# A change to a kernel

A Trainium2 kernel in raw Bass for eight cores. Each change is traced through the code before it is run; then its result is given, and at the end why.

## The inputs

From the reference program:

~~~python
D_MODEL = 1024
BATCH = 8
SEQ = 2048
DEPTH = 2
N_MIXERS = 2
GMLP_CHUNK = 128
GMLP_WIDTH = 2 * D_MODEL
GMLP_GROUPS = 8
GMLP_GROUP_DIM = GMLP_WIDTH // GMLP_GROUPS
N_HEADS = 8
HEAD_DIM = D_MODEL // N_HEADS
MOBA_BLOCK = 256
MOBA_TOPK = 3
MOBA_QCHUNK = 16
ROPE_THETA = 10000.0
D_FF = 2816
CONV_WIDTH = 3
EPS = 1e-6
NEG_INF = -1e30
N_A_LAYERS = (DEPTH + 1) // 2
N_B_LAYERS = DEPTH // 2
def setup_inputs(seed: int = 0) -> dict:
    key = jax.random.key(seed)
    ks = jax.random.split(key, 16)
    f32 = jnp.float32
    nrm = lambda k, shape, s: jax.random.normal(k, shape, f32) * s
    return {
        "x": nrm(ks[0], (BATCH, SEQ, D_MODEL), 1.0),
        "mix_norm": 1.0 + nrm(ks[1], (DEPTH, D_MODEL), 0.05),
        "a_w_in": nrm(ks[2], (N_A_LAYERS, D_MODEL, 2 * GMLP_WIDTH), D_MODEL ** -0.5),
        "a_v_gain": 1.0 + nrm(ks[3], (N_A_LAYERS, GMLP_WIDTH), 0.05),
        "a_w_s": nrm(ks[4], (N_A_LAYERS, GMLP_GROUPS, GMLP_CHUNK, GMLP_CHUNK), GMLP_CHUNK ** -0.5),
        "a_b_s": 1.0 + nrm(ks[5], (N_A_LAYERS, GMLP_GROUPS, GMLP_CHUNK), 0.1),
        "a_w_out": nrm(ks[6], (N_A_LAYERS, GMLP_WIDTH, D_MODEL), GMLP_WIDTH ** -0.5),
        "b_w_qkv": nrm(ks[7], (N_B_LAYERS, D_MODEL, 3 * D_MODEL), D_MODEL ** -0.5),
        "b_w_o": nrm(ks[8], (N_B_LAYERS, D_MODEL, D_MODEL), D_MODEL ** -0.5),
        "ffn_norm": 1.0 + nrm(ks[9], (DEPTH, D_MODEL), 0.05),
        "ffn_w_up": nrm(ks[10], (DEPTH, D_MODEL, 2 * D_FF), D_MODEL ** -0.5),
        "ffn_conv_w": nrm(ks[11], (DEPTH, CONV_WIDTH, 2 * D_FF), CONV_WIDTH ** -0.5),
        "ffn_conv_b": nrm(ks[12], (DEPTH, 2 * D_FF), 0.02),
        "ffn_w_down": nrm(ks[13], (DEPTH, D_FF, D_MODEL), D_FF ** -0.5),
        "final_norm": 1.0 + nrm(ks[14], (D_MODEL,), 0.05),
    }
~~~

## The kernel

This version passes the check below. Parts that the changes do not touch are left out, as marked.

~~~python
import numpy as np
import concourse.bass as bass
import concourse.mybir as mybir
from concourse.bass_utils import run_bass_kernel_spmd
F32 = mybir.dt.float32
BF16 = mybir.dt.bfloat16
I32 = mybir.dt.int32
AF = mybir.ActivationFunctionType
ALU = mybir.AluOpType
AX = mybir.AxisListType
D = 1024
SEQ = 2048
# ... lines 13 to 16 left out
BIG = 3.0e38
SLOTS = 4
# ... lines 19 to 55 left out
class Signal:
    def __init__(self, nc, name, steps, by=1):
        self.sem = nc.alloc_semaphore(name)
        self.at = {step: by * (n + 1) for n, step in enumerate(steps)}
        self.last = by * len(self.at)
NORMS = (0, 2, 1, 3, 4)
HALVES = range(2)
# ... lines 63 to 74 stand in the diff
SQ_SLOT = {k: n % 4 for n, k in enumerate(k for k in SQ if k[0] != 3)}
SQ_BEFORE = {k: m for m, k in zip([k for k in SQ if k[0] != 3], [k for k in SQ if k[0] != 3][4:])}
for _tt in TILES:
    for _c in CHUNKS:
# ... lines 79 to 81 left out
NT = [(g, tt) for g in NORMS for tt in TILES]
# ... lines 83 to 90 left out
STEPS = [(t, n) for t in TILES for n in range(2 * t + 2)]
NS = len(STEPS)
# ... lines 93 to 100 stand in the diff
ROPES = sorted(ROPE, key=ROPE.get)
def first_col(t, n):
# ... lines 103 to 107 left out
def chunks_in(h, i):
    if h == 7:
        return []
    first = i + sum(STEPS[k][1] == 0 for k in range(i))
    return [first, first + 1] if STEPS[i][1] == 0 else [first]
# ... lines 113 to 115 left out
def extras_in(h, i):
# ... lines 117 to 122 left out
        x.append(("out", h, 0))
    if i == 8:
# ... lines 125 to 131 stand in the diff
    if h == 7 and i in OUT_IN_LAST:
        tt, a, b = OUT_IN_LAST[i]
        x += [("wo", 1, tt, dc) for dc in range(a, b)]
    if h == 7 and i in (9, 15):
        x.append(("stat", 0 if i == 9 else 1))
    return x
def extras_behind(h):
    if h % 4 != 3:
        return []
# ... lines 141 to 158 stand in the diff
def bank_done_before(h, i):
    t, n = STEPS[i]
# ... lines 161 to 170 left out
def slab_order():
    seq = []
    for half in HALVES:
# ... lines 174 to 181 left out
    for h in HEADS:
# ... lines 183 to 188 left out
def build_nc():
    nc = bass.Bass("TRN2", target_bir_lowering=False)
# ... lines 191 to 199 left out
    def alloc(name, shape, dt, at=None):
        n = 2 if dt == BF16 else 4
        for s_ in shape[1:]:
            n *= s_
        off = sb_off[0] if at is None else at
        off = (off + 63) // 64 * 64
        assert off + n <= SB_LIMIT, (name, off, n)
        t = nc.alloc_sbuf_tensor_at(name, list(shape), dt, offset=off)
        if at is None:
            sb_off[0] = off + n
        return t
    hT = alloc("hT", [128, 8, SEQ], F32)
    yT = alloc("yT", [128, 8, SEQ], BF16)
# ... lines 213 to 217 left out
    wsb_at = (sb_off[0] + 63) // 64 * 64
# ... lines 219 to 223 left out
    km32 = alloc("km32", [128, 8], F32)
    kmb = alloc("kmb", [128, 8], BF16)
# ... lines 226 to 258 left out
    qT, kT, vh = [], [], []
    set_at = sb_off[0]
    for s_ in range(2):
        qT.append(alloc("qT%d" % s_, [128, SEQ], BF16))
        kT.append(alloc("kT%d" % s_, [128, SEQ], BF16))
# ... lines 264 to 270 stand in the diff
    sb_off[0] = conv_at
    kf = alloc("kf", [128, 640], F32, at=conv_at)
    pT = [alloc("pT%d" % i, [128, 2, 512], BF16) for i in range(2)] + [pT2]
    r1 = alloc("r1", [128, 2, 512], F32)
# ... lines 275 to 278 left out
    mrep3.append(alloc("mrep3_1", [128, 3, 512], BF16))
    late = cst_at + 4 * C_WS
# ... lines 281 to 287 stand in the diff
    negb = alloc("negb", [128, 8, 8], F32, at=small_at + 512)
    elig = alloc("elig", [128, 8, 8], BF16, at=small_at + 768)
    nm = alloc("nm", [128, 8, 8], BF16, at=small_at + 896)
# ... lines 291 to 298 left out
    def sig(name, steps, by=1):
        return Signal(nc, name, steps, by)
    SLABS = slab_order()
    SLAB_AT = {key: i for i, key in enumerate(SLABS)}
# ... lines 303 to 313 left out
    iota_done = sig("iota_done", ["io_f", "pcol", "tpos", "cm", "blk"])
# ... lines 315 to 317 left out
    masks_set = sig("masks_set", ["cm", "elig", "negb", "ones_v0", "ones_v1"])
    table = sig("table", ["freq", "sin", "cos"])
    sq_act = sig("sq_act", [k for k in SQ if act_squares(*k)])
    sq_dve = sig("sq_dve", [k for k in SQ if not act_squares(*k)])
# ... lines 322 to 329 stand in the diff
    WO = [(half, dc, tt) for half in HALVES for dc, tt in WO_ORDER[half]]
    v_mm, v_gelu, v_sq = sig("v_mm", VB), sig("v_gelu", VB), sig("v_sq", VB)
    ssq_zero, ss_sum, rv_sqrt, rv_ok = (sig(n, HALVES) for n in ("ssq_zero", "ss_sum", "rv_sqrt", "rv_ok"))
    v_scaled = sig("v_scaled", [(half, ch) for half in HALVES for ch in CHUNKS])
# ... lines 334 to 337 left out
    DN_ORDER = [[(dc, tt) for dc in CHUNKS for tt in TILES], tile_by_tile(TILES)]
# ... lines 339 to 345 left out
    HU = [(h, u) for h in HEADS for u in units_of(h)]
    ST = [(h, i) for h in HEADS for i in range(NS)]
    OB = [(h, t, x) for h in HEADS for t in TILES for x in range(2)]
    OT = [(h, t) for h in HEADS for t in TILES]
    WB = [(hg, tt, dc) for hg in range(2) for tt in TILES for dc in CHUNKS]
    unit_mm = sig("unit_mm", HU)
# ... lines 352 to 359 stand in the diff
    p_own = sig("p_own", [(h, i) for h, i in ST if STEPS[i][1] >= 2 * STEPS[i][0]])
# ... lines 361 to 365 left out
    for half in HALVES:
# ... lines 367 to 378 left out
    for h in HEADS:
# ... lines 380 to 384 left out
    def wait_h(e, g, tt, c):
        if g == 0:
            e.wait_ge(x_in[tt, c // 4].sem, x_in[tt, c // 4].last)
# ... lines 388 to 393 left out
    def ts(tt):
        return slice(tt * 512, (tt + 1) * 512)
    def gain(g, c):
        return cst[:, C_GAIN + g * 8 + c:C_GAIN + g * 8 + c + 1]
# ... lines 398 to 403 left out
    def bank_of(*user):
        return a_bank[BANK[user]]
    scale = float(128 ** -0.5)
    def pe_sums(e, g, tt, cs):
        bank = bank_of("stat", tt)[:, :] if g == 3 else pb[STAT[g][tt % 2]]
        for c in cs:
            if c == 0 and g == 3:
                pe_take(e, "stat", tt)
            elif c == 0 and tt >= 2:
                e.wait_ge(rs_ln.sem, rs_ln.at[g, tt - 2])
            if act_squares(g, tt, c):
                e.wait_ge(sq_act.sem, sq_act.at[g, tt, c])
            else:
                e.wait_ge(sq_dve.sem, sq_dve.at[g, tt, c])
            if (g, tt, c) == (0, 0, 0):
                e.wait_ge(setup.sem, setup.at["ones"])
# ... lines 420 to 429 stand in the diff
            for kh in range(2):
# ... lines 431 to 434 left out
            for ch in CHUNKS:
                t0, i = half * 1024 + ch * 128, vb * 8 + ch
                if half == 0 and vb == 0 and ch % 4 == 0:
                    pe_sums(e, 0, ch // 4, CHUNKS)
                if half == 0 and vb in (2, 3) and ch == 0:
                    pe_sums(e, 0, vb, CHUNKS)
                if half == 1 and (vb, ch) == (0, 2):
                    pe_sums(e, 2, 0, (7,))
                    pe_sums(e, 2, 1, (7,))
# ... lines 444 to 447 left out
                for k in CHUNKS:
# ... lines 449 to 453 left out
                    mm = e.matmul(pb[i % 6], lhsT=yT[:, k, t0:t0 + 128], rhs=wv[k // 4][:, k % 4, :], start=k == 0, stop=k == 7)
                mm.then_inc(v_mm.sem, 1)
    def pe_gmlp_u(e, half, p):
        fc, tt = p // 2, p % 2
# ... lines 458 to 465 left out
        for k in CHUNKS:
            mm = e.matmul(pb[p % 4], lhsT=wu[:, k, :], rhs=yT[:, k, ts(half * 2 + tt)], start=k == 0, stop=k == 7)
        mm.then_inc(u_mm.sem, 1)
    def pe_gmlp_mix(e, half, q):
        fc, tt = q // 2, q % 2
# ... lines 471 to 483 left out
    def pe_gmlp_out(e, half):
        for m, (dc, tt) in enumerate(WO_ORDER[half]):
# ... lines 486 to 493 left out
            wo = wt[:, 0:2048].rearrange("p (k c) -> p k c", k=16)
# ... lines 495 to 498 left out
            for k in range(16):
                mm = e.matmul(pb[m % 6], lhsT=wo[:, k, :], rhs=uT[:, k, ts(tt)], start=k == 0, stop=k == 15)
            mm.then_inc(wo_mm.sem, 1)
            if half == 0 and dc >= 1:
                pe_sums(e, 2, tt, (dc - 1,))
            if half == 1 and dc >= 4:
                for back, c in SUMS_BEHIND[dc]:
                    if tt >= back:
                        pe_sums(e, 2, 2 + tt - back, (c,))
    def pe_gmlp(e):
        for half in HALVES:
# ... lines 510 to 515 left out
    def pe_ffn(e, l):
        g = 2 + l
        for G in range(2):
            for j in range(11):
# ... lines 520 to 522 left out
                for tt in TILES:
                    n = 4 * j + tt
                    for b, w in enumerate("gu"):
# ... lines 526 to 532 left out
                        for k in CHUNKS:
                            if G == 0 and j == 0 and b == 0:
                                pe_wait_y(e, g, tt, k)
# ... lines 536 to 542 stand in the diff
                    if tt == 0:
                        e.wait_ge(wx_landed[dc - 4].sem, wx_landed[dc - 4].at[l])
# ... lines 545 to 554 left out
                for k in range(11):
                    mm = e.matmul(pb[banks[m % len(banks)]], lhsT=wd[:, k, :], rhs=actT[:, k, ts(tt)], start=k == 0, stop=k == 10)
                mm.then_inc(dn_mm.sem, 1)
                if G == 1 and dc >= 4:
                    for back, c in SUMS_BEHIND[dc]:
                        if tt >= back:
                            pe_sums(e, 1 if l == 0 else 4, tt - back, (c,))
    def pe_take(e, *user):
        before = BEFORE[user]
        if before is None:
            last = DN_ORDER[1][28 + BANK[user]]
            e.wait_ge(dn_add.sem, dn_add.at[(0, 1, *last)])
            return
        what, at = before[0], before[1:]
        if what == "unit" and at[1] < 8:
            e.wait_ge(r1_ok.sem, r1_ok.at[at])
        elif what == "unit":
            e.wait_ge(vh_ok.sem, vh_ok.at[at])
        elif what == "gate":
            e.wait_ge(gate.sem, gate.at[at[0], "gm"])
        elif what == "flip":
            e.wait_ge(mrow_ok.sem, mrow_ok.at[at[0]])
        elif what == "out":
            e.wait_ge(at_ok.sem, at_ok.at[at])
        elif what == "stat":
            e.wait_ge(rs_ln.sem, rs_ln.at[3, at[0]])
# ... lines 581 to 593 stand in the diff
            pe_take(e, "unit", h, u)
        if kind == "v":
            wvh = slab("Wvh%d" % h)[0][:, 0:1024].rearrange("p (k c) -> p k c", k=8)
            for c4 in range(2 * half, 2 * half + 2):
                tch = tt * 4 + c4
                for k in CHUNKS:
                    mm = e.matmul(bank[:, c4 * 128:(c4 + 1) * 128], lhsT=yT[:, k, tch * 128:(tch + 1) * 128], rhs=wvh[:, k, :],
                                  start=k == 0, stop=k == 7)
        else:
            wqk = slab("Wqk%d" % h)[0][:, 0:2048].rearrange("p (k b c) -> p k b c", k=8, b=2)
            for k in range(4 * half, 4 * half + 4):
                if h == 0 and kind == "k":
                    pe_wait_y(e, 1, tt, k)
                mm = e.matmul(bank[:, :], lhsT=wqk[:, k, "qk".index(kind), :], rhs=yT[:, k, ts(tt)], start=k == 0, stop=k == 7)
        if half == 1:
            mm.then_inc(unit_mm.sem, 1)
# ... lines 610 to 615 stand in the diff
        mm.then_inc(gate_mm.sem, 1)
    def pe_flip_mask(e, h):
        pe_take(e, "flip", h)
        e.wait_ge(gate.sem, gate.at[h, "nm"])
        rows = bank_of("flip", h)[0:8, :].bitcast(BF16)
        for a in range(8):
            mm = e.transpose(rows[:, a * 128:(a + 1) * 128], nm[:, a, :], ident[:, :])
        mm.then_inc(flip_mm.sem, 1)
# ... lines 624 to 630 left out
    def pe_wo(e, hg, tt, dc):
        wt, landed, value = slab("Wob%d_%d" % (hg, dc // 4))
        wo = wt[:, (dc % 4) * 512:(dc % 4 + 1) * 512].rearrange("p (k c) -> p k c", k=4)
# ... lines 634 to 637 left out
        pe_take(e, "wo", hg, tt, dc)
        for k in range(4):
            mm = e.matmul(bank_of("wo", hg, tt, dc)[:, :], lhsT=wo[:, k, :], rhs=attnT[:, k, ts(tt)], start=k == 0, stop=k == 3)
        mm.then_inc(wb_mm.sem, 1)
    def pe_extra(e, what, *at):
        if what == "gate":
            pe_gate(e, *at)
        elif what == "flip":
            pe_flip_mask(e, *at)
# ... lines 647 to 660 stand in the diff
            kt = 2 * n + j
            mm = e.matmul(pair[g % 2][:, j, c0:512], lhsT=kT[s][:, kt * 128:(kt + 1) * 128],
                          rhs=qT[s][:, t * 512 + c0:(t + 1) * 512], start=True, stop=True)
        mm.then_inc(score_mm.sem, 1)
    def pe_pv(e, h, i):
# ... lines 666 to 669 left out
        elif n >= 2 * t:
            e.wait_ge(p_own.sem, p_own.at[h, i])
# ... lines 672 to 675 left out
        for x in range(2):
# ... lines 677 to 679 left out
            for j in range(2):
                kt = 2 * n + j
                for qi in range(2):
                    ql = 2 * x + qi
                    if kt <= 4 * t + ql:
                        mm = e.matmul(o_bank[x][:, qi * O_STEP:qi * O_STEP + 129], lhsT=p[:, j, ql * 128:(ql + 1) * 128],
# ... lines 686 to 695 stand in the diff
            pe_score(e, 0, i)
        for h in HEADS:
            for i in range(NS):
# ... lines 699 to 701 left out
                for c in chunks_in(h, i):
                    pe_chunk(e, h + 1, c)
                for extra in extras_in(h, i):
# ... lines 705 to 711 stand in the diff
    def act_square(e, g, tt, c):
        wait_h(e, g, tt, c)
        square_slot_free(e, g, tt, c)
        e.activation(out=(sqb3 if g == 3 else sqb)[:, SQ_SLOT[g, tt, c], :], in_=hT[:, c, ts(tt)], func=AF.Square).then_inc(sq_act.sem, 1)
    def rs_of(g, tt):
        return (rs3 if g == 3 else rs)[:, tt % 2, :]
    def act_rsqrt(e, g, tt):
        e.wait_ge(stat_mm.sem, stat_mm.at[g, tt, 7])
        if (g, tt) == (0, 0):
            e.wait_ge(setup.sem, setup.at["eps"])
# ... lines 722 to 732 stand in the diff
        e.activation(out=rs_of(g, tt), in_=rs_of(g, tt), func=AF.Exp, scale=-0.5).then_inc(rs_ok.sem, 1)
    def act_gmlp(e):
        for c in (0, 2, 4, 6):
            act_square(e, 0, 0, c)
        act_rsqrt(e, 0, 0)
        for half in HALVES:
            e.wait_ge(ssq_zero.sem, ssq_zero.at[half])
            for vb in range(4):
                for ch in CHUNKS:
                    if half == 0 and (vb, ch) in ((0, 4), (2, 0), (3, 0)):
                        act_rsqrt(e, 0, max(1, vb))
                    if half == 1 and (vb, ch) == (0, 2):
                        act_rsqrt(e, 2, 0)
                        act_rsqrt(e, 2, 1)
                    e.wait_ge(v_mm.sem, v_mm.at[half, vb, ch])
                    if half == 1 and vb == 0 and ch in (0, 6):
                        e.wait_ge(tab_out[ch // 6].sem, tab_out[ch // 6].last)
# ... lines 750 to 752 left out
                    e.activation(out=junk[:, :], in_=v, func=AF.Square, accum_out=ssq[:, ch, vb:vb + 1]).then_inc(v_sq.sem, 1)
            e.wait_ge(ss_sum.sem, ss_sum.at[half])
            e.activation(out=rv[:, :], in_=ss[:, :], func=AF.Sqrt, scale=1.0 / 2048, bias=epst[:, :]).then_inc(rv_sqrt.sem, 1)
            for p in range(32):
                fc, tt = p // 2, p % 2
                e.wait_ge(u_mm.sem, u_mm.at[half, fc, tt])
                e.activation(out=uT[:, fc, ts(tt)], in_=pb[p % 4], func=AF.Gelu_apprx_tanh).then_inc(u_gelu.sem, 1)
            if half == 0:
                e.wait_ge(setup.sem, setup.at["sign"])
                e.activation(out=s_pcol[:, 2:3], in_=s_pcol[:, 2:3], func=AF.Exp, scale=-float(np.log(ROPE_THETA)) / 64.0).then_inc(table.sem, 1)
                for c in CHUNKS:
# ... lines 764 to 768 left out
            else:
                for c in CHUNKS:
                    act_square(e, 2, 2, c)
                act_rsqrt(e, 2, 2)
                for c in CHUNKS:
                    act_square(e, 2, 3, c)
                act_rsqrt(e, 2, 3)
# ... lines 776 to 778 left out
    def act_ffn(e, l):
        for G in range(2):
            for n in range(44):
                j, tt, i = n // 4, n % 4, (44 * G + n) % R
                jj, c0 = G * 11 + j, 2 + 512 * (n % 4)
                for b, w, a, t, chunk in ((0, "g", ag, tg, jj), (1, "u", au, tu, 22 + jj)):
# ... lines 785 to 790 left out
                    e.activation(out=a[:, c0:c0 + 512], in_=bank[:, :], func=AF.Copy).then_inc(evac.sem, 1)
# ... lines 792 to 795 left out
                    e.activation(out=t[:, i, :], in_=bank[:, :], func=AF.Identity, scale=cw(l, chunk, 2), bias=cb(l, chunk)).then_inc(evac.sem, 1)
# ... lines 797 to 799 left out
        for tt in TILES:
            for c in CHUNKS:
                act_square(e, 1 if l == 0 else 4, tt, c)
            act_rsqrt(e, 1 if l == 0 else 4, tt)
# ... lines 804 to 807 left out
    def act_unit(e, h, u):
        kind, tt = UNITS[u]
        if kind == "v":
# ... lines 811 to 816 stand in the diff
        if g == 0:
            e.wait_ge(masks_set.sem, masks_set.at["negb"])
        if g >= 3:
            e.wait_ge(pv_mm.sem, pv_mm.at[(g - 3) // NS, (g - 3) % NS])
        e.activation(out=pT[g % 3][:, :, c0:512], in_=pair[g % 2][:, :, c0:512], func=AF.Exp, scale=scale).then_inc(p_exp.sem, 1)
    def act_turned(e, h, t):
# ... lines 823 to 825 left out
        e.activation(out=attnT[:, h % 4, ts(t)], in_=bank_of("out", h, t)[:, :].bitcast(BF16)[:, 0:512], func=AF.Copy).then_inc(at_ok.sem, 1)
    def act_squares_of(e, extras):
        for extra in extras:
            if extra[0] == "wo" and extra[1] == 1 and act_squares(3, extra[2], extra[3]):
                act_square(e, 3, extra[2], extra[3])
    def act_attn(e):
        for u in units_of(0):
            act_unit(e, 0, u)
        for i in range(AHEAD):
            act_exp(e, 0, i)
        for h in HEADS:
            for i in range(NS):
                ahead = step_ahead(h, i, AHEAD)
                if ahead:
# ... lines 840 to 846 stand in the diff
                    if extra[0] == "out":
                        act_turned(e, *extra[1:])
                if h == 7 and i in (10, 16):
                    act_rsqrt(e, 3, 0 if i == 10 else 1)
            if h == 7:
                act_squares_of(e, extras_in(7, NS - 1))
# ... lines 853 to 861 stand in the diff
        e.tensor_single_scalar(out=ident[:, :], in_=io_f[:, 0:128], scalar=0.0, op=ALU.is_equal).then_inc(setup.sem, 1)
        e.memset(ones[:, :], 1.0).then_inc(setup.sem, 1)
        e.memset(epst[:, :], EPS).then_inc(setup.sem, 1)
        e.tensor_single_scalar(out=msk[:, :], in_=io_f[:, 0:128], scalar=0.0, op=ALU.is_ge).then_inc(setup.sem, 1)
        e.wait_ge(iota_done.sem, iota_done.at["pcol"])
        e.tensor_single_scalar(out=s_pcol[:, 1:2], in_=s_pcol[:, 0:1], scalar=64.0, op=ALU.is_ge).then_inc(setup.sem, 1)
        e.wait_ge(setup.sem, setup.at["half"])
        e.scalar_tensor_tensor(out=s_pcol[:, 2:3], in0=s_pcol[:, 1:2], scalar=-64.0, in1=s_pcol[:, 0:1], op0=ALU.mult,
                               op1=ALU.add).then_inc(setup.sem, 1)
        e.tensor_scalar(out=s_pcol[:, 3:4], in0=s_pcol[:, 1:2], scalar1=-2.0, scalar2=1.0, op0=ALU.mult, op1=ALU.add).then_inc(setup.sem, 1)
    def dve_mixing_weights(e):
        e.wait_ge(setup.sem, setup.at["msk"])
        e.wait_ge(cst_in[1].sem, cst_in[1].last)
        e.tensor_tensor(out=wsb[:, :, :], in0=cst[:, C_WS:C_WS + 1024].rearrange("p (g t) -> p g t", g=8),
                        in1=msk[:, :].unsqueeze(1).to_broadcast([128, 8, 128]), op=ALU.mult).then_inc(setup.sem, 1)
    def dve_angle(e, w, n):
# ... lines 878 to 880 left out
        if n == 0:
            if w == "sin":
                e.wait_ge(iota_done.sem, iota_done.at["tpos"])
                e.wait_ge(table.sem, table.at["freq"])
            e.tensor_scalar(out=dst[:, :], in0=s_kf[:, :], scalar1=s_pcol[:, 2:3], scalar2=0.0 if w == "sin" else float(np.pi / 2),
                            op0=ALU.mult, op1=ALU.add).then_inc(angle.sem, 1)
            return
        e.wait_ge(angle.sem, angle.at["cos", 0] if (w, n) == ("sin", 1) else angle.at["sin", 5] if n == 1 else angle.at[w, n - 1])
        if n == 1:
            e.tensor_scalar(out=s_ktmp[:, :], in0=dst[:, :], scalar1=float(1.0 / (2 * np.pi)), scalar2=None, op0=ALU.mult).then_inc(angle.sem, 1)
        elif n == 2:
            e.tensor_copy(out=s_kf[:, :], in_=s_ktmp[:, :]).then_inc(angle.sem, 1)
        elif n in (3, 4):
            e.scalar_tensor_tensor(out=dst[:, :], in0=s_kf[:, :], scalar=-c1 if n == 3 else -c2, in1=dst[:, :], op0=ALU.mult,
# ... lines 895 to 897 left out
    def dve_sign(e):
        e.wait_ge(table.sem, table.at["sin"])
        e.tensor_scalar(out=s_sin[:, :], in0=s_sin[:, :], scalar1=s_pcol[:, 3:4], scalar2=None, op0=ALU.mult).then_inc(angle.sem, 1)
    def dve_square(e, g, tt, c):
        if act_squares(g, tt, c):
            return
        wait_h(e, g, tt, c)
        square_slot_free(e, g, tt, c)
        e.tensor_tensor(out=(sqb3 if g == 3 else sqb)[:, SQ_SLOT[g, tt, c], :], in0=hT[:, c, ts(tt)], in1=hT[:, c, ts(tt)],
# ... lines 907 to 914 stand in the diff
            e.scalar_tensor_tensor(out=hT[:, c, ts(tt)] if g == 4 else yT[:, c, ts(tt)], in0=hT[:, c, ts(tt)], scalar=gain(g, c),
                                   in1=rs_of(g, tt), op0=ALU.mult, op1=ALU.mult).then_inc(y_dve.sem, 1)
    def dve_mixed(e, half, q):
        fc, tt = q // 2, q % 2
# ... lines 919 to 922 left out
        e.scalar_tensor_tensor(
# ... lines 924 to 926 left out
            in1=cst[:, C_BB + gr * 128:C_BB + (gr + 1) * 128].unsqueeze(1).to_broadcast([128, 4, 128]),
            op0=ALU.mult, op1=ALU.add).then_inc(t1_ok.sem, 1)
        e.wait_ge(t1_ok.sem, t1_ok.at[half, fc, tt])
        e.wait_ge(u_gelu.sem, u_gelu.at[half, fc, tt])
        e.tensor_tensor(out=uT[:, fc, ts(tt)], in0=t1[:, tt, :], in1=uT[:, fc, ts(tt)], op=ALU.mult).then_inc(us_ok.sem, 1)
    def dve_gmlp(e):
        e.memset(ssq[:, :, :], 0.0).then_inc(ssq_zero.sem, 1)
        for tt in TILES:
            for c in CHUNKS:
                dve_square(e, 0, tt, c)
            dve_y(e, 0, tt, CHUNKS)
            if tt == 2:
                dve_mixing_weights(e)
        for half in HALVES:
            if half == 1:
                e.wait_ge(ss_sum.sem, ss_sum.at[0])
                e.memset(ssq[:, :, :], 0.0).then_inc(ssq_zero.sem, 1)
                dve_y(e, 2, 0, CHUNKS)
                dve_y(e, 2, 1, CHUNKS)
            e.wait_ge(v_sq.sem, v_sq.at[half, 3, 7])
            e.reduce_sum(out=ss[:, :], in_=ssq[:, :, :], axis=AX.X).then_inc(ss_sum.sem, 1)
# ... lines 948 to 950 left out
            for ch in CHUNKS:
                e.tensor_scalar(out=vtm[:, ch, :], in0=vtm[:, ch, :], scalar1=rv[:, ch:ch + 1], scalar2=None, op0=ALU.mult).then_inc(v_scaled.sem, 1)
            for q in range(32):
                dve_mixed(e, half, q)
            for m, (dc, tt) in enumerate(WO_ORDER[half]):
                gs = ts(half * 2 + tt)
                e.wait_ge(wo_mm.sem, wo_mm.at[half, dc, tt])
                e.tensor_tensor(out=hT[:, dc, gs], in0=pb[m % 6], in1=hT[:, dc, gs], op=ALU.add).then_inc(wo_add.sem, 1)
# ... lines 959 to 962 left out
                if half == 1 and tt == 1 and dc >= 5:
                    dve_y(e, 2, 2, {5: (0, 1, 2), 6: (3, 4, 5), 7: (6, 7)}[dc])
    def dve_ffn(e, l):
        dve_y(e, 2 + l, 3, CHUNKS)
# ... lines 967 to 969 left out
        for G in range(2):
            for n in range(44):
                i, c0, jj = (44 * G + n) % R, 2 + 512 * (n % 4), G * 11 + n // 4
                for k in (1, 0):
                    for w, a, t, chunk in (("g", ag, tg, jj), ("u", au, tu, 22 + jj)):
# ... lines 975 to 979 left out
                        e.scalar_tensor_tensor(out=t[:, i, :], in0=a[:, lo:lo + 512], scalar=cw(l, chunk, k), in1=t[:, i, :],
                                               op0=ALU.mult, op1=ALU.add).then_inc(tap.sem, 1)
# ... lines 982 to 985 left out
            for m, (dc, tt) in enumerate(DN_ORDER[G]):
                e.wait_ge(dn_mm.sem, dn_mm.at[l, G, dc, tt])
                e.tensor_tensor(out=hT[:, dc, ts(tt)], in0=pb[banks[m % len(banks)]], in1=hT[:, dc, ts(tt)], op=ALU.add).then_inc(dn_add.sem, 1)
                if G == 1 and dc == 4 and tt >= 2:
                    dve_y(e, 1 if l == 0 else 4, tt - 2, (6, 7))
                if G == 1 and dc >= 5 and tt >= 1:
                    dve_y(e, 1 if l == 0 else 4, tt - 1, {5: (0, 1), 6: (2, 3), 7: (4, 5)}[dc])
        dve_y(e, 1 if l == 0 else 4, 2, (6, 7))
        if l == 1:
            dve_y(e, 4, 3, CHUNKS)
    def dve_gate(e, l, G, n):
        i = (44 * G + n) % R
        e.wait_ge(gate_gelu.sem, gate_gelu.at[l, G, n])
        e.wait_ge(tap.sem, tap.at[l, G, n, "u0"])
# ... lines 1000 to 1006 stand in the diff
        e.wait_ge(masks_set.sem, masks_set.at["elig"])
        e.tensor_scalar(out=negb[:, :, :], in0=elig[:, :, :], scalar1=-1.0, scalar2=1e30, op0=ALU.add, op1=ALU.mult).then_inc(masks_set.sem, 1)
        for s in range(2):
            e.memset(vh[s][:, :, 128:130], 1.0).then_inc(masks_set.sem, 1)
    def dve_rope(e, h, u):
        k, cols = ROPE[h, u], ts(UNITS[u][1])
        e.wait_ge(unit_mm.sem, unit_mm.at[h, u])
        if k == 0:
            e.wait_ge(cos_in.sem, cos_in.last)
            e.wait_ge(sin_in.sem, sin_in.last)
        if k >= 2:
            e.wait_ge(rope_ok.sem, rope_ok.at[ROPES[k - 2]])
        e.tensor_tensor(out=r2[0:64, k % 2, :], in0=bank_of("unit", h, u)[64:128, :], in1=sinT[64:128, cols], op=ALU.mult).then_inc(r2_ok.sem, 1)
        e.tensor_tensor(out=r2[64:128, k % 2, :], in0=bank_of("unit", h, u)[0:64, :], in1=sinT[0:64, cols], op=ALU.mult).then_inc(r2_ok.sem, 1)
        e.tensor_tensor(out=r1[:, k % 2, :], in0=bank_of("unit", h, u)[:, :], in1=cosT[:, cols], op=ALU.mult).then_inc(r1_ok.sem, 1)
# ... lines 1022 to 1032 stand in the diff
            e.wait_ge(masks_set.sem, masks_set.at["negb"])
# ... lines 1034 to 1048 stand in the diff
            e.wait_ge(mask_out.sem, mask_out.at[h - 1])
        e.tensor_copy(out=mrow[:, :], in_=bank_of("flip", h)[0:8, :].bitcast(BF16)).then_inc(mrow_ok.sem, 1)
    def dve_masks(e, h, i):
# ... lines 1052 to 1060 stand in the diff
                mask_in = mask_in2 if t == 2 else mask_in3
                e.wait_ge(mask_in.sem, mask_in.at[h])
# ... lines 1063 to 1067 left out
            e.tensor_tensor(out=p[:, :, a:b], in0=p[:, :, a:b], in1=rows.unsqueeze(1).to_broadcast([128, 2, b - a]),
                            op=ALU.min).then_inc(p_sel.sem, 1)
    def dve_normalize(e, h, t, x):
        last = STEPS.index((t, 2 * t + x))
        e.wait_ge(pv_mm.sem, pv_mm.at[h, last])
# ... lines 1073 to 1080 left out
        e.tensor_tensor(out=an[:, t % 2, x, :, :], in0=tiles[:, :, 0:128], in1=rec[:, x, :].unsqueeze(2).to_broadcast([128, 2, 128]),
                        op=ALU.mult).then_inc(an_ok.sem, 1)
    def dve_wo(e, hg, tt, dc):
# ... lines 1084 to 1086 left out
        e.tensor_tensor(out=hT[:, dc, ts(tt)], in0=bank_of("wo", hg, tt, dc)[:, :], in1=hT[:, dc, ts(tt)], op=ALU.add).then_inc(wb_add.sem, 1)
    def dve_extra(e, what, *at):
        if what == "gate":
            dve_gates(e, *at)
        elif what == "flip":
# ... lines 1092 to 1099 stand in the diff
            if n == 0:
                dve_y(e, 1, 3, CHUNKS)
# ... lines 1102 to 1104 left out
        for h in HEADS:
            for i in range(NS):
                done = bank_done_before(h, i)
                if done and not (h == 4 and i == 0):
                    dve_normalize(e, *done)
                after = step_ahead(h, i, 1)
                if after:
# ... lines 1112 to 1128 stand in the diff
            while issued[0] < min(SLAB_AT[key] + 1 + ahead, len(SLABS)):
                i = issued[0]
                name = SLABS[i][0]
                o, ne = offs[name]
                if i >= SLOTS:
                    done, step = slab_done[SLABS[i - SLOTS]]
                    e.wait_ge(done.sem, done.at[step])
                e.dma_start(out=wslots[i % SLOTS][:, 0:ne], in_=wts_d[:, o:o + ne]).then_inc(w_landed[i % SLOTS].sem, 16)
                issued[0] += 1
        def load_rest(name, turn, slots, first):
# ... lines 1139 to 1152 stand in the diff
        load_through(("Wv0_1", 0), 0)
        e.wait_ge(x_in[1, 0].sem, x_in[1, 0].last)
# ... lines 1155 to 1157 left out
        e.iota(s_kf[:, :], pattern=[[1, SEQ]], base=0, channel_multiplier=0, allow_small_or_imprecise_dtypes=True).then_inc(iota_done.sem, 1)
# ... lines 1159 to 1162 left out
        load_through(("Wd0_1_0", 0))
        e.wait_ge(tap.sem, tap.at[0, 1, 43, "u0"])
# ... lines 1165 to 1172 stand in the diff
            load_through(("Wqk%d" % h, 0))
            for u in ropes_of(h):
                kind, tt = UNITS[u]
                k = ROPE[h, u]
                e.wait_ge(r1_ok.sem, r1_ok.at[h, u])
                e.wait_ge(r2_ok.sem, r2_ok.at[h, u])
                e.tensor_tensor(out=(qT if kind == "q" else kT)[h % 2][:, ts(tt)], in0=r1[:, k % 2, :], in1=r2[:, k % 2, :],
# ... lines 1180 to 1186 stand in the diff
        load_rest("Wd1_1_%d", 1, wxd, 4)
    def sp_program(e):
        def load_x(tt, hf):
            e.dma_start(out=hT[:, 4 * hf:4 * hf + 4, ts(tt)], in_=xT_d[4 * hf:4 * hf + 4, :, ts(tt)].rearrange("c p t -> p c t")
# ... lines 1191 to 1211 left out
        for t_ in tab_out:
            e.wait_ge(t_.sem, t_.last)
# ... lines 1214 to 1216 left out
        for h in HEADS:
            e.wait_ge(mrow_ok.sem, mrow_ok.at[h])
            e.dma_start(out=mask_d[h], in_=mrow[:, :]).then_inc(mask_out.sem, 16)
            e.wait_ge(mask_out.sem, mask_out.at[h])
            if h > 0:
                e.wait_ge(p_sel.sem, p_sel.at[h - 1, STEPS.index((2, 4))])
            e.dma_start(out=mrep2[:, :, :], in_=mask_d[h][0:4, 0:512].partition_broadcast(128)).then_inc(mask_in2.sem, 16)
            e.dma_start(out=mrep2d[:, :], in_=mask_d[h][4, 256:512].partition_broadcast(128)).then_inc(mask_in2.sem, 16)
            if h > 0:
                e.wait_ge(p_sel.sem, p_sel.at[h - 1, STEPS.index((3, 6))])
# ... lines 1227 to 1230 left out
        for tt in range(3):
            e.wait_ge(y_dve.sem, y_dve.at[4, tt, 7])
            e.dma_start(out=out_d[:, :, ts(tt)].rearrange("c p t -> p c t"), in_=hT[:, :, ts(tt)]).then_inc(out_done.sem, 16)
        for c in (0, 2, 4, 6):
            e.wait_ge(y_dve.sem, y_dve.at[4, 3, c + 1])
            e.dma_start(out=out_d[c:c + 2, :, ts(3)].rearrange("c p t -> p c t"), in_=hT[:, c:c + 2, ts(3)]).then_inc(out_done.sem, 16)
        e.wait_ge(out_done.sem, out_done.last)
    with nc.Block() as block:
        @block.tensor
        def _(e):
# ... lines 1241 to 1244 left out
            pe_sums(e, 4, 3, (6, 7))
# ... lines 1246 to 1337 left out
    return np.stack(outs, axis=0).astype(np.float32)
~~~

## The check

Each version is built for the chip and then run in the instruction-level simulator with its race detector on. The run must end, and the outputs must be finite and agree with the reference within bounds. A version can fail by a data race, a semaphore race, a deadlock, NaN or inf, wrong values, a read of memory that it has not written, or a refusal by the build. The simulator fills memory that was never written with NaN and refuses most reads of bytes that still belong to an earlier tile.

## Change 1, to the kernel above

~~~diff
--- before.py
+++ after.py
@@ -63,12 +63,8 @@
 TILES = range(4)
 CHUNKS = range(8)
 HEADS = range(8)
-def pool_makes(g, tt, c):
-    return (g, tt) == (3, 0)
 def act_squares(g, tt, c):
-    if g == 0:
-        return tt == 0 and c % 2 == 0
-    return g != 3 or c % 2 == 0
+    return g != 0 or tt == 0 and c % 2 == 0
 SQ = [(0, tt, c) for tt in TILES for c in CHUNKS]
 SQ += [(2, tt, c) for c in CHUNKS for tt in range(2)] + [(2, tt, c) for tt in (2, 3) for c in CHUNKS]
 SQ += [(g, tt, c) for g in (1, 3, 4) for tt in TILES for c in CHUNKS]
@@ -93,8 +89,9 @@
 UNITS = [("k", 0), ("k", 1), ("k", 2), ("k", 3), ("q", 2), ("q", 3), ("q", 0), ("q", 1), ("v", 0), ("v", 1), ("v", 2), ("v", 3)]
 AHEAD = 2
 FIRST_UNITS = (0, 1, 2, 8, 9, 10, 4, 3, 5, 6, 7, 11)
+OTHER_UNITS = (0, 1, 8, 2, 3, 9, 4, 5, 10, 6, 7, 11)
 def units_of(h):
-    return FIRST_UNITS if h == 0 else tuple(range(12))
+    return FIRST_UNITS if h == 0 else OTHER_UNITS
 def ropes_of(h):
     return [u for u in units_of(h) if u < 8]
 ROPE = {(h, u): 8 * h + n for h in range(8) for n, u in enumerate(ropes_of(h))}
@@ -125,7 +122,7 @@
         x.append(("out", h, 1))
     if i == (13 if h == 7 else 15):
         x.append(("out", h, 2))
-    if h < 7 and i == 13:
+    if h < 7 and i == 14:
         x.append(("gate", h + 1))
     if h < 7 and i == 17:
         x.append(("flip", h + 1))
@@ -141,18 +138,18 @@
     if h == 3:
         return [("wo", 0, tt, dc) for tt in range(3) for dc in range(8)] + [("out", 3, 3)] + [("wo", 0, 3, dc) for dc in range(8)]
     last = [("wo", 1, 3, dc) for dc in range(8)]
-    return [("out", 7, 3)] + last[:2] + [("stat", 2)] + last[2:] + [("stat", 3)]
+    return [("out", 7, 3)] + last + [("stat", 2), ("stat", 3)]
 def bank_users():
     order = [("unit", 0, u) for u in units_of(0)] + [("gate", 0)]
     for h in range(8):
         for i in range(NS):
-            order += [("unit", h + 1, c // 2) for c in chunks_in(h, i) if c % 2 == 0]
+            order += [("unit", h + 1, units_of(h + 1)[c // 2]) for c in chunks_in(h, i) if c % 2 == 0]
             order += extras_in(h, i)
         order += extras_behind(h)
     bank, before, last = {}, {}, {}
     b = 1
     for user in order:
-        b = user[2] % 2 if user[0] == "unit" and user[1] else 1 - b
+        b = OTHER_UNITS.index(user[2]) % 2 if user[0] == "unit" and user[1] else 1 - b
         bank[user], before[user], last[b] = b, last.get(b), user
     return bank, before
 BANK, BEFORE = bank_users()
@@ -264,7 +261,8 @@
         vh.append(alloc("vh%d" % s_, [128, 16, 130], BF16))
     sqb3 = alloc("sqb3", [128, 8, 512], BF16, at=set_at)
     rs3 = alloc("rs3", [128, 2, 512], F32, at=set_at + 8192)
-    cmpt = alloc("cmpt", [128, 8, 8, 8], BF16)
+    top = alloc("top", [128, 8, 8], F32)
+    junk_k = alloc("junk_k", [128, 2, 256], BF16)
     mrep2d = alloc("mrep2d", [128, 256], BF16)
     pT2 = alloc("pT2", [128, 2, 512], BF16)
     assert sb_off[0] <= conv_at
@@ -281,7 +279,7 @@
     r2 = alloc("r2", [128, 2, 512], F32, at=late)
     an = alloc("an", [128, 2, 2, 2, 128], BF16, at=late + 4096)
     mrow = alloc("mrow", [8, 1024], BF16, at=late + 6144)
-    cm = alloc("cm", [128, 2, 256], BF16, at=wsb_at)
+    cm = alloc("cm", [128, 128], BF16, at=wsb_at)
     mrep3d = alloc("mrep3d", [128, 256], BF16, at=wsb_at + 1024)
     gm = alloc("gm", [128, 8, 8], F32, at=small_at)
     rank = alloc("rank", [128, 8, 8], F32, at=small_at + 256)
@@ -322,8 +320,7 @@
     stat_mm = sig("stat_mm", SQ)
     rs_ln = sig("rs_ln", NT)
     rs_ok = sig("rs_ok", NT)
-    y_dve = sig("y_dve", [(g, tt, c) for g, tt in NT for c in CHUNKS if not pool_makes(g, tt, c)])
-    y_half, y_pool = (sig(n, [(g, tt, c) for g, tt in NT for c in CHUNKS if pool_makes(g, tt, c)]) for n in ("y_half", "y_pool"))
+    y_dve = sig("y_dve", [(g, tt, c) for g, tt in NT for c in CHUNKS])
     VB = [(half, vb, ch) for half in HALVES for vb in range(4) for ch in CHUNKS]
     UT = [(half, fc, tt) for half in HALVES for fc in range(16) for tt in range(2)]
     WO_ORDER = [[(dc, tt) for dc in CHUNKS for tt in range(2)], tile_by_tile(range(2))]
@@ -352,8 +349,10 @@
     r1_ok, rope_ok = sig("r1_ok", ROPES), sig("rope_ok", ROPES)
     r2_ok = sig("r2_ok", ROPES, 2)
     vh_ok = sig("vh_ok", [(h, u) for h in HEADS for u in range(8, 12)])
-    km_sum, km_ok, gate_mm, flip_mm, mrow_ok = (sig(n, HEADS) for n in ("km_sum", "km_ok", "gate_mm", "flip_mm", "mrow_ok"))
-    gate = sig("gate", [(h, w) for h in HEADS for w in ("gm", "cmp", "rank", "sel", "nm")])
+    km_zero, km_ok, gate_mm, flip_mm, mrow_ok = (sig(n, HEADS) for n in ("km_zero", "km_ok", "gate_mm", "flip_mm", "mrow_ok"))
+    km_sum = sig("km_sum", [(h, n) for h in HEADS for n in range(8)])
+    gate = sig("gate", [(h, w) for h in HEADS for w in ("gm", "top", "nm")])
+    gate_top = sig("gate_top", [(h, a) for h in HEADS for a in range(8)])
     mask_out = sig("mask_out", HEADS, 16)
     mask_in2, mask_in3 = sig("mask_in2", HEADS, 32), sig("mask_in3", HEADS, 48)
     score_mm, p_exp, pv_mm = sig("score_mm", ST), sig("p_exp", ST), sig("pv_mm", ST)
@@ -420,10 +419,7 @@
             e.matmul(bank, lhsT=ones[:, :], rhs=(sqb3 if g == 3 else sqb)[:, SQ_SLOT[g, tt, c], :], start=c == 0,
                      stop=c == 7).then_inc(stat_mm.sem, 1)
     def pe_wait_y(e, g, tt, c):
-        if pool_makes(g, tt, c):
-            e.wait_ge(y_pool.sem, y_pool.at[g, tt, c])
-        else:
-            e.wait_ge(y_dve.sem, y_dve.at[g, tt, c])
+        e.wait_ge(y_dve.sem, y_dve.at[g, tt, c])
     def pe_gmlp_v(e, half):
         for vb in range(4):
             wv = []
@@ -536,7 +532,7 @@
                             mm = e.matmul(pb[bank], lhsT=wu[:, k, b, :], rhs=yT[:, k, ts(tt)], start=k == 0, stop=k == 7)
                         mm.then_inc(up_mm.sem, 1)
                         if G == 0 and n == 0 and b == 0:
-                            pe_sums(e, g, 3, (6, 7))
+                            pe_sums(e, g, 3, (6, 7) if l == 0 else CHUNKS)
             for m, (dc, tt) in enumerate(DN_ORDER[G]):
                 if G == 1 and dc >= 4:
                     wt = wxd[dc - 4]
@@ -581,13 +577,13 @@
         else:
             e.wait_ge(wb_add.sem, wb_add.at[at])
     def pe_chunk(e, h, c):
-        u, half = c // 2, c % 2
+        u, half = units_of(h)[c // 2], c % 2
         kind, tt = UNITS[u]
         bank = bank_of("unit", h, u)
         if c == 0:
             wt, landed, value = slab("Wqk%d" % h)
             e.wait_ge(landed, value)
-        if c == 16:
+        if (u, half) == (8, 0):
             wt, landed, value = slab("Wvh%d" % h)
             e.wait_ge(landed, value)
         if half == 0:
@@ -610,6 +606,7 @@
     def pe_gate(e, h):
         pe_take(e, "gate", h)
         e.wait_ge(km_ok.sem, km_ok.at[h])
+        e.wait_ge(rope_ok.sem, rope_ok.at[h, 5])
         for a in range(8):
             mm = e.matmul(bank_of("gate", h)[:, a * 8:(a + 1) * 8], lhsT=qT[h % 2][:, (8 + a) * 128:(9 + a) * 128], rhs=kmb[:, :],
                           start=True, stop=True)
@@ -647,14 +644,14 @@
         elif what == "out":
             pe_turn_out(e, *at)
         elif what == "stat":
-            pe_sums(e, 3, at[0], range(6) if at[0] == 3 else CHUNKS)
+            pe_sums(e, 3, at[0], CHUNKS)
         else:
             pe_wo(e, *at)
     def pe_score(e, h, i):
         t, n = STEPS[i]
         c0, s, g = first_col(t, n), h % 2, h * NS + i
-        if i == 0:
-            e.wait_ge(rope_ok.sem, rope_ok.at[h, 7])
+        if n == 0 and t < 2:
+            e.wait_ge(rope_ok.sem, rope_ok.at[h, UNITS.index(("q", t))])
         if g >= 2:
             e.wait_ge(p_exp.sem, p_exp.at[(g - 2) // NS, (g - 2) % NS])
         for j in range(2):
@@ -686,10 +683,9 @@
                                       rhs=vh[s][:, kt, 0:129], start=kt == 0 and qi == 0, stop=kt == 4 * t + ql, skip_group_check=True)
         mm.then_inc(pv_mm.sem, 1)
     def pe_attn(e):
-        for n, u in enumerate(units_of(0)):
-            pe_chunk(e, 0, 2 * u)
-            pe_chunk(e, 0, 2 * u + 1)
-            if n == 0:
+        for c in range(24):
+            pe_chunk(e, 0, c)
+            if c == 1:
                 pe_sums(e, 1, 3, (6, 7))
         pe_gate(e, 0)
         for i in range(AHEAD):
@@ -705,7 +701,8 @@
                     pe_extra(e, *extra)
                 pe_pv(e, h, i)
             for extra in extras_behind(h):
-                pe_extra(e, *extra)
+                if extra != ("stat", 3):
+                    pe_extra(e, *extra)
     def square_slot_free(e, g, tt, c):
         if (g, tt, c) in SQ_BEFORE:
             e.wait_ge(stat_mm.sem, stat_mm.at[SQ_BEFORE[g, tt, c]])
@@ -722,11 +719,7 @@
         if tt >= 2 or g in (2, 1, 4):
             main = [k for k in NT if k[0] != 3]
             done = (g, tt - 2) if g == 3 else main[main.index((g, tt)) - 2]
-            for c in (6, 7):
-                if pool_makes(*done, c):
-                    e.wait_ge(y_pool.sem, y_pool.at[(*done, c)])
-                else:
-                    e.wait_ge(y_dve.sem, y_dve.at[(*done, c)])
+            e.wait_ge(y_dve.sem, y_dve.at[(*done, 7)])
         bank = bank_of("stat", tt)[:, :] if g == 3 else pb[STAT[g][tt % 2]]
         e.activation(out=rs_of(g, tt), in_=bank, func=AF.Ln, scale=1.0 / D, bias=epst[:, :]).then_inc(rs_ln.sem, 1)
         e.wait_ge(rs_ln.sem, rs_ln.at[g, tt])
@@ -811,6 +804,19 @@
             e.wait_ge(unit_mm.sem, unit_mm.at[h, u])
             e.activation(out=vh[h % 2][:, tt * 4:(tt + 1) * 4, 0:128], in_=bank_of("unit", h, u)[:, :].rearrange("p (a c) -> p a c", a=4),
                          func=AF.Copy).then_inc(vh_ok.sem, 1)
+        if u == 5:
+            act_key_means(e, h)
+    def act_key_means(e, h):
+        e.wait_ge(rope_ok.sem, rope_ok.at[h, 3])
+        e.wait_ge(km_zero.sem, km_zero.at[h])
+        if h > 0:
+            e.wait_ge(gate_mm.sem, gate_mm.at[h - 1])
+        for n in range(8):
+            e.activation(out=junk_k[:, n % 2, :], in_=kT[h % 2][:, n * 256:(n + 1) * 256], func=AF.Copy, accum_out=km32[:, n:n + 1]).then_inc(km_sum.sem, 1)
+            if n >= 1:
+                e.wait_ge(km_sum.sem, km_sum.at[h, n - 1])
+        e.wait_ge(km_sum.sem, km_sum.at[h, 7])
+        e.activation(out=kmb[:, :], in_=km32[:, :], func=AF.Copy, scale=1.0 / 256).then_inc(km_ok.sem, 1)
     def act_exp(e, h, i):
         c0, g = first_col(*STEPS[i]), h * NS + i
         e.wait_ge(score_mm.sem, score_mm.at[h, i])
@@ -840,7 +846,7 @@
                     act_exp(e, *ahead)
                 for c in chunks_in(h, i):
                     if c % 2 == 1:
-                        act_unit(e, h + 1, c // 2)
+                        act_unit(e, h + 1, units_of(h + 1)[c // 2])
                 if h == 7 and i > 0:
                     act_squares_of(e, extras_in(7, i - 1))
                 for extra in extras_in(h, i):
@@ -853,9 +859,8 @@
             for extra in extras_behind(h):
                 if extra[0] == "out":
                     act_turned(e, *extra[1:])
-                if extra == ("wo", 1, 3, 3):
-                    act_rsqrt(e, 3, 2)
                 act_squares_of(e, [extra])
+        act_rsqrt(e, 3, 2)
         act_rsqrt(e, 3, 3)
     def dve_setup(e):
         e.wait_ge(iota_done.sem, iota_done.at["io_f"])
@@ -907,8 +912,6 @@
                         op=ALU.mult).then_inc(sq_dve.sem, 1)
     def dve_y(e, g, tt, cs):
         for c in cs:
-            if pool_makes(g, tt, c):
-                continue
             e.wait_ge(rs_ok.sem, rs_ok.at[g, tt])
             if (g, tt, c) == (0, 0, 0):
                 e.wait_ge(cst_in[0].sem, cst_in[0].last)
@@ -1000,7 +1003,7 @@
         e.tensor_tensor(out=actT[:, n // 4, ts(n % 4)], in0=tg[:, i, :], in1=tu[:, i, :], op=ALU.mult).then_inc(act_ok.sem, 1)
     def dve_attn_consts(e):
         e.wait_ge(iota_done.sem, iota_done.at["blk"])
-        e.tensor_scalar(out=cm[:, :, :], in0=kf[:, 0:512].rearrange("p (j i) -> p j i", j=2), scalar1=0.0, scalar2=BIG,
+        e.tensor_scalar(out=cm[:, :], in0=kf[:, 0:128], scalar1=0.0, scalar2=BIG,
                         op0=ALU.is_ge, op1=ALU.mult).then_inc(masks_set.sem, 1)
         e.tensor_single_scalar(out=elig[:, :, :], in_=kf[:, 512:576].rearrange("p (a b) -> p a b", a=8), scalar=0.0,
                                op=ALU.is_ge).then_inc(masks_set.sem, 1)
@@ -1022,11 +1025,10 @@
     def dve_unit(e, h, u):
         if u < 8:
             dve_rope(e, h, u)
-        if u == 5:
-            e.wait_ge(rope_ok.sem, rope_ok.at[h, 3])
-            e.reduce_sum(out=km32[:, :], in_=kT[h % 2][:, :].rearrange("p (n t) -> p n t", n=8), axis=AX.X).then_inc(km_sum.sem, 1)
-            e.wait_ge(km_sum.sem, km_sum.at[h])
-            e.tensor_scalar(out=kmb[:, :], in0=km32[:, :], scalar1=1.0 / 256, scalar2=None, op0=ALU.mult).then_inc(km_ok.sem, 1)
+        if u == 4:
+            if h > 0:
+                e.wait_ge(km_ok.sem, km_ok.at[h - 1])
+            e.memset(km32[:, :], 0.0).then_inc(km_zero.sem, 1)
     def dve_gates(e, h):
         e.wait_ge(gate_mm.sem, gate_mm.at[h])
         if h == 0:
@@ -1034,15 +1036,13 @@
         e.tensor_tensor(out=gm[:, :, :], in0=bank_of("gate", h)[:, 0:64].rearrange("p (a b) -> p a b", a=8), in1=negb[:, :, :],
                         op=ALU.add).then_inc(gate.sem, 1)
         e.wait_ge(gate.sem, gate.at[h, "gm"])
-        e.tensor_tensor(out=cmpt[:, :, :, :], in0=gm[:, :, :].unsqueeze(2).to_broadcast([128, 8, 8, 8]),
-                        in1=gm[:, :, :].unsqueeze(3).to_broadcast([128, 8, 8, 8]), op=ALU.is_gt).then_inc(gate.sem, 1)
-        e.wait_ge(gate.sem, gate.at[h, "cmp"])
-        e.reduce_sum(out=rank[:, :, :], in_=cmpt[:, :, :, :], axis=AX.X).then_inc(gate.sem, 1)
-        e.wait_ge(gate.sem, gate.at[h, "rank"])
-        e.scalar_tensor_tensor(out=rank[:, :, :], in0=rank[:, :, :], scalar=3.0, in1=elig[:, :, :], op0=ALU.is_lt,
+        for a in range(8):
+            e.max(out=top[:, a, :], in_=gm[:, a, :]).then_inc(gate_top.sem, 1)
+        e.wait_ge(gate_top.sem, gate_top.at[h, 7])
+        e.tensor_tensor(out=rank[:, :, :], in0=gm[:, :, :], in1=top[:, :, 2:3].to_broadcast([128, 8, 8]), op=ALU.is_ge).then_inc(gate.sem, 1)
+        e.wait_ge(gate.sem, gate.at[h, "top"])
+        e.scalar_tensor_tensor(out=nm[:, :, :], in0=rank[:, :, :], scalar=BIG, in1=elig[:, :, :], op0=ALU.mult,
                                op1=ALU.mult).then_inc(gate.sem, 1)
-        e.wait_ge(gate.sem, gate.at[h, "sel"])
-        e.tensor_scalar(out=nm[:, :, :], in0=rank[:, :, :], scalar1=BIG, scalar2=None, op0=ALU.mult).then_inc(gate.sem, 1)
     def dve_mask_rows(e, h):
         e.wait_ge(flip_mm.sem, flip_mm.at[h])
         if h > 0:
@@ -1052,9 +1052,9 @@
         t, n = STEPS[i]
         p = pT[(h * NS + i) % 3]
         if n >= 2 * t:
-            own = slice((n - 2 * t) * 256, (n - 2 * t) * 256 + 256)
+            own = bass.AP(tensor=p, offset=(n - 2 * t) * 256, ap=[[1024, 128], [512 + 128, 2], [1, 128]])
             e.wait_ge(p_exp.sem, p_exp.at[h, i])
-            e.tensor_tensor(out=p[:, :, own], in0=p[:, :, own], in1=cm[:, :, :], op=ALU.min).then_inc(p_own.sem, 1)
+            e.tensor_tensor(out=own, in0=own, in1=cm[:, :].unsqueeze(1).to_broadcast([128, 2, 128]), op=ALU.min).then_inc(p_own.sem, 1)
         if masked_cols(t, n):
             a, b = masked_cols(t, n)
             if n == 0:
@@ -1092,8 +1092,6 @@
             dve_mask_rows(e, *at)
         elif what == "wo":
             dve_wo(e, *at)
-            if at[0] == 1:
-                dve_square(e, 3, at[1], at[2])
     def dve_attn(e):
         for n, u in enumerate(units_of(0)):
             dve_unit(e, 0, u)
@@ -1112,17 +1110,21 @@
                     dve_masks(e, *after)
                 for c in chunks_in(h, i):
                     if c % 2 == 1:
-                        dve_unit(e, h + 1, c // 2)
+                        dve_unit(e, h + 1, units_of(h + 1)[c // 2])
                 for extra in extras_in(h, i):
                     dve_extra(e, *extra)
-                if h == 7 and i in (17, 18, 19):
-                    dve_y(e, 3, 1, {17: (0, 1, 2), 18: (3, 4, 5), 19: (6, 7)}[i])
+                if h == 7 and 12 <= i:
+                    dve_y(e, 3, 0, (i - 12,))
             if h % 4 == 3:
                 dve_normalize(e, h, 3, 1)
             for extra in extras_behind(h):
                 dve_extra(e, *extra)
-                if extra == ("wo", 1, 3, 5):
-                    dve_y(e, 3, 2, CHUNKS)
+                if extra == ("out", 7, 3):
+                    dve_y(e, 3, 1, (0, 1))
+                if extra[:3] == ("wo", 1, 3) and extra[3] < 6:
+                    dve_y(e, 3, 1, (extra[3] + 2,))
+            if h == 7:
+                dve_y(e, 3, 2, CHUNKS)
     def pool_program(e):
         issued = [0]
         def load_through(key, ahead=SLOTS - 1):
@@ -1139,14 +1141,6 @@
             for i in range(4):
                 o, ne = offs[name % (4 + i)]
                 e.dma_start(out=slots[i][:, 0:ne], in_=wts_d[:, o:o + ne]).then_inc(wx_landed[i].sem, 16)
-        def pool_y(g, tt):
-            for c in CHUNKS:
-                e.wait_ge(rs_ok.sem, rs_ok.at[g, tt])
-                if c >= 2:
-                    e.wait_ge(y_pool.sem, y_pool.at[g, tt, c - 2])
-                e.tensor_tensor(out=r1[:, c % 2, :], in0=hT[:, c, ts(tt)], in1=rs_of(g, tt), op=ALU.mult).then_inc(y_half.sem, 1)
-                e.wait_ge(y_half.sem, y_half.at[g, tt, c])
-                e.tensor_scalar(out=yT[:, c, ts(tt)], in0=r1[:, c % 2, :], scalar1=gain(g, c), scalar2=None, op0=ALU.mult).then_inc(y_pool.sem, 1)
         e.iota(io_f[:, :], pattern=[[1, 256]], base=0, channel_multiplier=-1, allow_small_or_imprecise_dtypes=True).then_inc(iota_done.sem, 1)
         e.iota(s_pcol[:, 0:1], pattern=[[0, 1]], base=0, channel_multiplier=1, allow_small_or_imprecise_dtypes=True).then_inc(iota_done.sem, 1)
         e.wait_ge(x_in[0, 0].sem, x_in[0, 0].last)
@@ -1165,8 +1159,7 @@
         load_rest("Wd0_1_%d", 0, wxd, 4)
         load_through(("Wqk0", 0))
         e.wait_ge(dn_mm.sem, dn_mm.at[0, 1, 7, 3])
-        e.iota(kf[:, 0:512].rearrange("p (j i) -> p j i", j=2), pattern=[[-128, 2], [1, 256]], base=0, channel_multiplier=-1,
-               allow_small_or_imprecise_dtypes=True).then_inc(iota_done.sem, 1)
+        e.iota(kf[:, 0:128], pattern=[[1, 128]], base=0, channel_multiplier=-1, allow_small_or_imprecise_dtypes=True).then_inc(iota_done.sem, 1)
         e.iota(kf[:, 512:576].rearrange("p (a b) -> p a b", a=8), pattern=[[1, 8], [-2, 8]], base=6, channel_multiplier=0,
                allow_small_or_imprecise_dtypes=True).then_inc(iota_done.sem, 1)
         for h in HEADS:
@@ -1180,7 +1173,6 @@
                                 op=ALU.add).then_inc(rope_ok.sem, 1)
             load_through(("Wvh%d" % h, 0))
         load_through(("Wob1_0", 0))
-        pool_y(3, 0)
         load_through(("Wup1_0", 0))
         load_through(("Wd1_1_0", 0))
         e.wait_ge(tap.sem, tap.at[1, 1, 43, "u0"])
~~~

### Trace

**Step 1. Hunks.**
- `act_squares`: ACT makes every g≠0 square; `pool_makes` goes.
- `OTHER_UNITS`: v units interleave with k and q for heads 1..7; `bank_users`, `pe_chunk`, `act_unit` and `dve_unit` go through `units_of`.
- Gate extra moves from i 13 to 14. Stat 2 moves behind all `wo 1,3`, and stat 3 runs in `pe_ffn`.
- `cmpt` (1024 B) is replaced by `top` (256 B) and `junk_k` (1024 B); `cm` shrinks to [128,128].
- `y_half` and `y_pool` go; `km_zero` and `gate_top` come; `km_sum` gets 64 steps and `gate` three per head.
- `pe_gate` waits for rope 5; `pe_score` waits for rope 6 at t=0 and rope 7 at t=1.
- Key means move to ACT with `accum_out`; top-3 uses `e.max`; the own mask is a hand-built AP.
- `dve_y` for g=3 is respread; `pool_y` goes; the iota covers 128 columns.

**Step 2. Own-mask AP.** `pT` is [128,2,512], so a row is 1024 elements. With `offset=(n - 2 * t) * 256` and `[[1024,128],[640,2],[1,128]]`, j=0 covers columns d..d+127 and j=1 covers 512+d+128 onward. The largest index is 256+640+127 = 1023, inside the row. Dim 0 steps exactly one row, as the Trainium skill's SBUF page requires. Key tile kt=2n+j meets its diagonal at ql=2(n-2t)+j, exactly these columns. Is the j=1, first-128 part now an unmasked leak? `if kt <= 4 * t + ql` skips it in PV: kt=4t+1 against ql=0 at n=2t. `cm` holds BIG where i-p ≥ 0, right for both blocks.

**Step 3. Top three.** `gm` is gate plus 0 or -1e30. `e.max` reads 8 values and writes 8 sorted ones, and `top[:, :, 2:3]` is the third. `rank` is 1 where gm ≥ third, and `nm` is rank·BIG·elig, so an ineligible block gets 0. BIG fits bf16. The eight maxes follow the wait on gate "gm", `rank` follows `gate_top` 7, and `nm` follows "top". Next head: could `rank` be rewritten under the old `nm` read? `dve_mask_rows` waited for `flip_mm`, and PE issued that after gate "nm". Closed.

**Step 4. Key means.** DVE zeroes `km32` at u=4 after `km_ok[h-1]`, the last read. ACT waits for `km_zero`, for rope 3 and for `gate_mm[h-1]`, which guards `kmb`. `junk_k` has two slots: n=2 reuses slot 0 after the n=1 trip waited for `km_sum` 0, and n=7 reuses slot 1 after the n=6 trip waited for 5. The final wait for 7 precedes the `kmb` write. The `accum_out` column is zeroed first, as `ssq` is. In order (0,1,2,8,9,10,4,3,5,...) of head 0, rope 3 precedes u=5 and the u=4 memset comes earlier on DVE.

**Step 5. Schedule of chunks.** STEPS starts lie at i=0,2,6,12, with NS=20. Chunk numbers: i=0 gives 0,1; i=6 gives 8,9; i=10 gives 13; i=12 gives 15,16; i=14 gives 18; i=19 gives 23. Unit 4 (position 6) ends at i=10 and unit 5 (position 7) at i=12. So `km_zero` comes at 10, `act_key_means` at 12 and the gate at 14. `pe_gate` waits for `km_ok` and for rope 5, which covers q2 and q3. No cycle: ACT's exp at step 12 needs score 14, which only needs steps already run.

**Step 6. Banks around the gate.** i=14 puts chunk 18 (unit 6, position 9) in bank 1; the gate takes bank 0 after unit 10, waiting for `vh_ok`. At i=15 chunk 19 ends unit 6, then `out 2` takes bank 1 and waits for `r1_ok` of unit 6. At i=16 unit 7 takes bank 0 and waits for gate "gm", which DVE makes at step 14. At i=17 flip takes bank 1 after `out 2`; unit 11 at i=18 waits for `mrow_ok`. No half-filled bank is taken.

**Step 7. Scores.** Rope order is 0..7. t=0 waits for rope 6 (q0), with all k before it, and the (h,2) score waits for rope 7. Steps 0 and 1 of the next head are issued at i=18 and 19, while unit 6 ended at 15 and unit 7 at 17. For head 0 the last ropes are also 6 and 7.

**Step 8. v earlier.** Head h+1 now writes `vh[(h+1)%2]` near i=3 of head h. The only wait is `unit_mm`. The last PV of head h-1 was issued before chunk 0, and the TensorE page says matmuls complete in program order, so it orders them. The weights: `load_through(("Wqk%d" % h, 0))` has a tuple key and default `ahead` 3. `Wvh` should lie inside that, though the slab order is in left-out lines. Head 0 already takes u=8 before its later ropes, so the load ahead is in use.

**Step 9. Norm 3 squares.** Stat 0 runs at PE step 9; ACT squares the extras of step i-1 at step i. ACT step 10 needs score 12, issued at PE step 10, so an odd-dc `wo 1,0` placed at step 9 would deadlock now. `OUT_IN_LAST` is left out; even ones there would already have hung, and a pair or longer range holds one. Tile 3 squares reuse slots of tile 2, if the left-out `SQ_BEFORE` maps them so, and wait for stat 2, which PE issues after all eight `wo 1,3`. Those need `wb_add` from DVE, and DVE waits there for `rs_ok(3,1)`, made at step 16. No cycle.

**Step 10. Norm 3 outputs.** y(3,0) goes one chunk a step at i=12..19; y(3,1) gets 0,1 after `out`, then 2..7 after dc 0..5; y(3,2) follows and y(3,3) comes in `dve_ffn`. This is the `y_dve` order. ACT's rsqrt(3,2) waits for y(3,0,7) and rsqrt(3,3) for y(3,1,7). `pe_wait_y` finds every key.

**Step 11. Stat banks against the FFN.** Banks from `out`: 0, then wo0=1 ... wo7=0, stat2=1, stat3=0, relative. Stat 3 keeps its bank; stat 2 is now the last user of the other, where wo7 was. `act_rsqrt(e, 3, 2)` may read it while PE is in `pe_ffn`. Tiles 2 and 3 wait for y(3,2), which implies the read; tiles 0 and 1 do not. Which banks they take and on what wait is in the left-out lines just before the up matmuls. An open risk, not a finding. Stat 3 itself waits for `wb_add` of wo7 through `pe_take`.

**Step 12. Space.** Growth is 256 B before `assert sb_off[0] <= conv_at`; the gap is not printed.

**Step 13. Weighing.** No printed line fails. The riskiest new access is the Ln read of stat 2's bank beside the first FFN matmuls, which no printed line closes for tiles 0 and 1; among the closed ones it is the early `vh` write, closed by `unit_mm` and PE order. The forecast is a pass, with a bank race as the main alternative.

Verdict before the run: it passes the check (chance of passing: 68 in 100).

### Result

The version passed the check. It also gave the right result on a Trainium2 chip.

## Why change 1 passed

A near version failed with a data race:

~~~text
RaceCondition: Single-core race (core 0)
READ(qT1_92) without proper synchronization with prior op WRITE(qT1_92) which is Pool instruction #130, but this READ is only synchronized with Pool instructions through #129.
Prior Instruction I-20049 :  PL TensorTensor out=[dt.bfloat16@qT1_92_set+1024:[[2048, 128], [1, 512]]] in=[dt.float32@r1_104_set:[[1024, 128], [1, 512]], dt.float32@r2_108_set:[[1024, 128], [1, 512]]] op=AluOpType.add  update:S[rope_ok]++1
[cut]
~~~

From that version to this one:

~~~diff
--- before.py
+++ after.py
@@ -607,4 +607,5 @@
         pe_take(e, "gate", h)
         e.wait_ge(km_ok.sem, km_ok.at[h])
+        e.wait_ge(rope_ok.sem, rope_ok.at[h, 5])
         for a in range(8):
             mm = e.matmul(bank_of("gate", h)[:, a * 8:(a + 1) * 8], lhsT=qT[h % 2][:, (8 + a) * 128:(9 + a) * 128], rhs=kmb[:, :],
@@ -1119,6 +1120,8 @@
             for extra in extras_behind(h):
                 dve_extra(e, *extra)
-                if h == 7 and extra[0] in ("out", "wo") and extra[-1] < 7:
-                    dve_y(e, 3, 1, (0, 1) if extra[0] == "out" else () if extra[-1] == 6 else (extra[-1] + 2,))
+                if extra == ("out", 7, 3):
+                    dve_y(e, 3, 1, (0, 1))
+                if extra[:3] == ("wo", 1, 3) and extra[3] < 6:
+                    dve_y(e, 3, 1, (extra[3] + 2,))
             if h == 7:
                 dve_y(e, 3, 2, CHUNKS)
~~~

The change could most easily have broken at `pe_gate`, which reads columns 1024 to 2047 of `qT[h % 2]`: q2 (unit 4) and q3 (unit 5), both written by Pool. `km_ok` proves only `rope_ok` 3, since `act_key_means` waits for that. In `OTHER_UNITS` the ropes run 0 to 7, so units 4 and 5 come after it. The added `e.wait_ge(rope_ok.sem, rope_ok.at[h, 5])` covers both.

The near version lacked that line. Its message names `qT1_92`, an odd head, and a Pool write at `+1024` of a 2048-element row. Counted in elements that is q2, the first rope after k3; this fits a read ordered only through #129. The reader is not named, but the repair points to the gate matmul: the second hunk issues the same `dve_y` calls as before, so the wait in `pe_gate` is the only line that changes what runs, and with it the version passed.

In the earlier kernel the same read was likely protected by `pe_take`: the gate took unit 7's bank and waited for its `r1_ok`, and DVE had waited two ropes back, for unit 5. Head 0 still has that chain. With the gate at 14 it follows unit 10 and waits for `vh_ok`, which carries no such order.

The rule comes from the code and the message: a wait covers only Pool writes up to its count.

The trace in hindsight. Step 5 decided it: "rope 5, which covers q2 and q3". Step 6 supplied the other half, that the gate now waits for `vh_ok`, but did not say that this removes an implied order. Steps 8, 9, 11 and 12 leaned on left-out lines: the slab order, `OUT_IN_LAST` and the slot map, the bank waits before the up matmuls, and the space before `conv_at`. The pass settles those for the simulator, the bank doubt of step 11 included; the chip gave the right result too, which shows no failure in that run.

To carry over. When extras or units are reordered, list for each moved read every producer it needs, and check whether a bank handover had been supplying an order that no explicit wait states.
